# Two-layer transformer trunk with attention and convolutional gated feed-forward in Winograd form

A Trainium2 kernel in Tile, and a series of changes to it. Each change is traced through the code, then its result is given.

In the `ffn` products each fp32 operand is split into a float32r high part and a low part, and `mm3` accumulates three TensorE products per operand pair into one of eight PSUM banks. `Weights` loads raw pieces by DMA, all but the first six into `t4` slots; in order, `get` hands them out split into `t8` pairs and `take` hands them out raw. In `ffn` the blocks in `SEVEN` use seven half-size products over sums of weights and activations, while the other blocks use plain products. ScalarE and VectorE apply the convolution taps and the gate, GpSimd multiplies the two halves into `hc` and stores them in `hD`, and `down` consumes pairs of blocks together with the precomputed weight sums in `dT`. Generators advanced by `step` interleave weight preparation with the products; dependences between engines follow the tiles that are read and written, and tiles of one tag share 16 `t8` or 10 `t4` slots.

## The kernel

This version passes the check below. Parts that the changes do not touch are left out, as marked.

~~~python
import itertools
from contextlib import ExitStack
import concourse.bass as bass
import concourse.tile as tile
from concourse import mybir
from concourse.masks import make_identity
from concourse._compat import with_exitstack
F32 = mybir.dt.float32
F32R = mybir.dt.float32r
BF16 = mybir.dt.bfloat16
AF = mybir.ActivationFunctionType
ALU = mybir.AluOpType
D = 1024
T = 512
NB = 4
KD = D // 128
HD = 64
DFF = 2816
NF = DFF // 128
EPS = 1e-6
NEG = -1e30
BIG = 3.0e38
SEVEN = tuple(range(3, 19))
ND = NF // 2
WARM = 6, 3
HALVES = [(slice(0, 1024),), (slice(0, 512), slice(512, 1024))]
LAST = 3
FILL = 26
class Weights:
    def __init__(self, nc, new_raw, new_pair, pieces):
        self.nc, self.new_raw, self.new_pair, self.pieces = nc, new_raw, new_pair, pieces
        self.ahead, self.ahead_dma = 4, 2
        self.raw, self.ready, self.half_done = {}, {}, []
        self.kept, self.added = {}, set()
        self.n_dma = self.n_split = self.n_get = 0
    def load(self, n):
        while self.n_dma < min(n, len(self.pieces)):
# ... lines 38 to 41 left out
            self.n_dma += 1
    def high(self, minus=False):
        if self.n_split < len(self.pieces):
            self.load(self.n_split + 1 + self.ahead_dma)
            raw, pair = self.raw.pop(self.n_split), self.new_pair()
            for s in HALVES[self.n_split < 2]:
                self.nc.scalar.copy(pair[:, 0, s], raw[:, s])
            if minus:
                self.nc.scalar.activation(pair[:, 1], raw, AF.Copy, scale=-1.0)
            self.half_done.append((raw, pair))
    def low(self):
        if self.half_done:
            raw, pair = self.half_done.pop()
            for s in HALVES[self.n_split < 2]:
                self.nc.vector.tensor_tensor(pair[:, 1, s], raw[:, s], pair[:, 0, s].bitcast(F32), ALU.subtract)
            if self.n_split in self.kept:
                self.kept[self.n_split] = raw
            self.ready[self.n_split] = (pair[:, 0], pair[:, 1])
            self.n_split += 1
    def take(self, k):
        self.load(self.n_split + k + self.ahead_dma)
        raws = [self.raw.pop(self.n_split + i) for i in range(k)]
        self.n_split += k
        return raws
    def low_added(self):
        if self.half_done:
            raw, pair = self.half_done.pop()
            self.nc.gpsimd.dma_start(pair[:, 1], raw, accum_op=ALU.add)
            self.ready[self.n_split] = (pair[:, 0], pair[:, 1])
            self.n_split += 1
    def high_added(self):
        self.high(True)
        self.low_added()
    def split(self, n):
        while self.n_split < min(n, len(self.pieces)):
# ... lines 77 to 80 left out
            self.low()
    def get(self):
        self.n_get += 1
        self.split(self.n_get + self.ahead - 1)
        return self.ready.pop(self.n_get - 1)
@with_exitstack
def trunk_kernel(ctx, tc, x, norm_gains, w_qkv_a, w_o_a, w_q_b, w_o_b, kv_norm, w_kvf, b_f,
# ... lines 88 to 90 left out
    cst = ctx.enter_context(tc.tile_pool(name="cst", bufs=1))
    p8 = ctx.enter_context(tc.tile_pool(name="p8", bufs=16))
    p4 = ctx.enter_context(tc.tile_pool(name="p4", bufs=10))
    p2 = ctx.enter_context(tc.tile_pool(name="p2", bufs=8))
    sml = ctx.enter_context(tc.tile_pool(name="sml", bufs=6))
    psp = ctx.enter_context(tc.tile_pool(name="psp", bufs=8, space=bass.MemoryType.PSUM))
    def t8(shape, dt=F32, name="t8"):
        return p8.tile(shape, dt, tag="t8", name=name)
    def t4(shape, dt=F32, name="t4"):
        return p4.tile(shape, dt, tag="t4", name=name)
    def t2(shape, dt=F32, name="t2"):
        return p2.tile(shape, dt, tag="t2", name=name)
    def bank(shape, name="bank"):
        return psp.tile(shape, F32, tag="ps", name=name)
    def small(n, name):
        return sml.tile([128, n], F32, tag=name, name=name)
    xv, outv = x[0], out[0]
    def cols(w, k0, nk, c0, nc_):
        return w[k0 * 128:(k0 + nk) * 128, c0:c0 + nc_].rearrange("(k p) c -> p k c", p=128)
    wqkv = w_qkv_a[0]
    pieces = []
    def add(f):
        pieces.append(f)
    for g in range(3):
# ... lines 115 to 124 left out
        if g == 0:
            for s in range(2):
                add(lambda raw, s=s: [(raw.rearrange("p (k c) -> p k c", k=4),
                                       cols(wqkv, 4 * s, 4, 1536, 256))])
    for s in range(4):
        add(lambda raw, s=s: [(raw.rearrange("p (k c) -> p k c", k=2), cols(wqkv, 2 * s, 2, 1792, 512))])
    def add_rows(w, chunks):
        for kc in chunks:
            add(lambda raw, kc=kc: [(raw, w[kc * 128:(kc + 1) * 128, :])])
    def add_cols(w, c):
        add(lambda raw, c=c: [(raw.rearrange("p (k c) -> p k c", k=8), cols(w, 0, 8, c, 128))])
    def add_quarters(w, c, i):
        add(lambda raw: [(raw[:, q * 512:q * 512 + 512].rearrange("p (k c) -> p k c", k=4),
                          cols(w, 4 * i, 4, q * DFF + c * 128, 128)) for q in range(2)])
    starts = []
    dT = [tc.dram_tile([ND, 128, 2048], F32, name=f"dT{l}") for l in range(2)]
    def add_ffn(l):
        starts.append(len(pieces))
        for c in range(NF):
            if c in SEVEN:
                for i in range(2):
                    add_quarters(w_up[l], c, i)
            else:
                add_cols(w_up[l], c * 128)
                add_cols(w_up[l], DFF + c * 128)
        for j in range(ND):
            add(lambda raw, j=j: [(raw[:, 0:512], w_down[l][j * 256:j * 256 + 128, 0:512]),
                                  (raw[:, 512:1024], dT[l][j, :, 0:512])])
            add(lambda raw, j=j: [(raw, dT[l][j, :, 512:1536])])
        add_rows(w_down[l], range(1, NF, 2))
    add_rows(w_o_a[0], range(6))
    add_ffn(0)
    def values_cols(kc, hf):
        return cols(w_kvf, kc, 2, 1024 + hf * 512, 512)
    def by_two(raw):
        return raw.rearrange("p (k c) -> p k c", k=2)
    v0 = len(pieces)
    for s in range(4):
        add(lambda raw, s=s: [(by_two(raw), values_cols(2 * s, 0))])
    for c in range(4):
        add_cols(w_kvf, c * 128)
    for s in range(2):
        add(lambda raw, s=s: [(by_two(raw), values_cols(4 + 2 * s, 1))])
    for c in range(4, 7):
        add_cols(w_kvf, c * 128)
    add_cols(w_q_b[0], 0)
    add_cols(w_kvf, 7 * 128)
    for c in range(1, 8):
        add_cols(w_q_b[0], c * 128)
# ... lines 174 to 176 left out
    def new_raw(n):
        if n >= 6:
            return t4([128, 1024], name="wraw")
        if n % 2 == 0:
            early.append(t8([128, 2, 1024], name="wearly"))
        return early[-1][:, n % 2]
    W = Weights(nc, new_raw, lambda: t8([128, 2, 1024], F32R, name="w"), pieces)
# ... lines 184 to 186 left out
    h = cst.tile([128, NB, D], F32, name="h")
    H2 = (slice(0, 512), slice(512, 1024))
    def load_x(b, i):
        sp.dma_start(h[:, b, H2[i]], xv[b * 128:(b + 1) * 128, H2[i]])
    def load_gain(src, name):
        t = t4([128, D], name=name)
        sp.dma_start(t, bass.AP(tensor=src.tensor, offset=src.offset, ap=[[0, 128], [1, D]]))
        return t
# ... lines 195 to 197 left out
    eps_t = cst.tile([128, 1], F32, name="eps_t")
    dve.memset(eps_t, EPS)
    warm = bank([128, 512], name="warm")
    def warm_up(n):
        for i in range(n):
            pe.matmul(warm, zero[:, 0:128], zero, start=True, stop=True)
# ... lines 204 to 217 left out
    act.activation(sml.tile([128, 1], F32, tag="sd", name="warm"), eps_t, AF.Sqrt)
    ident = cst.tile([128, 128], F32, name="ident")
    make_identity(nc, ident)
    gain0 = sml.tile([128, 8], F32, tag="gain0", name="gain0", bufs=1)
# ... lines 222 to 225 left out
    mask0 = cst.tile([128, 256], F32, name="mask0")
    mask2 = cst.tile([128, 128], F32, name="mask2")
# ... lines 228 to 230 left out
    pool.affine_select(mask0[:, 128:256], mask0[:, 128:256], pattern=[[-1, 128]], compare_op=ALU.is_ge,
                       fill=NEG, base=0, channel_multiplier=1)
    def mm3(o, ah, al, bh, bl, first, last, shared=False):
        pe.matmul(o, ah, bh, start=first, stop=False, skip_group_check=shared)
        pe.matmul(o, ah, bl, start=False, stop=False, skip_group_check=shared)
        pe.matmul(o, al, bh, start=False, stop=last, skip_group_check=shared)
# ... lines 237 to 245 left out
    def normed(b, r, gain):
        xn = t4([128, D], name="xn")
        for s, g in zip(H2, gain):
            dve.scalar_tensor_tensor(xn[:, s], h[:, b, s], r, g, ALU.mult, ALU.mult)
        return xn
    def by_half(gain):
        return [gain[:, s] for s in H2]
    class Mix:
        def __init__(self, gain):
            self.gain, self.st = gain, {}
        def half(self, b, n, hf, o):
            self.part(b, n, o, H2[hf], n == 1)
        def part(self, b, n, o, s, last):
            if n == 0:
                self.st[b] = (small(2, "ss"), t4([128, D], name="mix"), small(1, "sd"), small(1, "vr"))
# ... lines 261 to 269 left out
            dve.tensor_tensor(m[:, s], o, self.gain[:, s], ALU.mult)
        def add(self, b, parts=(slice(0, D),), done=None):
            _, m, sd, _ = self.st.pop(b)
            r = small(1, "rs")
            dve.reciprocal(r, sd)
            for s in parts:
                dve.scalar_tensor_tensor(h[:, b, s], m[:, s], r, h[:, b, s], ALU.mult, ALU.add)
                if done is not None:
                    done(s)
    def new_xT(name):
        hi = [t8([128, 4, T], F32R, name=f"{name}h{i}") for i in range(2)]
        lo = [t8([128, 4, T], F32R, name=f"{name}l{i}") for i in range(2)]
        return hi, lo
    def transpose_in(b, xn, xT):
        pts = []
        for i in range(2):
            pt = bank([128, 4, 128], name="xt_ps")
            pts.append(pt)
            for k in range(4):
                pe.transpose(pt[:, k, :], xn[:, (4 * i + k) * 128:(4 * i + k + 1) * 128], ident)
            s = slice(b * 128, b * 128 + 128)
            hi, lo = xT[0][i], xT[1][i]
            act.copy(hi[:, :, s], pt)
            dve.tensor_tensor(lo[:, :, s], pt, hi[:, :, s].bitcast(F32), ALU.subtract)
        return pts
    def xs(xT, kc, s):
        return xT[0][kc // 4][:, kc % 4, s], xT[1][kc // 4][:, kc % 4, s]
    def feat_mm(w, xT, o, s):
        wh, wl = (t.rearrange("p (k c) -> p k c", k=8) for t in w)
        for kc in range(KD):
            bh, bl = xs(xT, kc, s)
            mm3(o[:, s], wh[:, kc, :], wl[:, kc, :], bh, bl, kc == 0, kc == KD - 1)
    ALL, LO, HI = slice(0, 512), slice(0, 256), slice(256, 512)
    class Proj:
        def __init__(self, KC, R, get_act):
            self.KC, self.R, self.get_act = KC, R, get_act
            self.w, self.banks, self.done = {}, {}, set()
        def weight(self, kc):
            while len(self.w) <= kc:
                self.w[len(self.w)] = W.get()
            return self.w[kc]
        def step(self, kc, b, hf):
            ah, al = self.get_act(kc)
            w = self.weight(kc)
            s = slice(b * 128, b * 128 + 128)
            if kc == 0:
                self.banks[b, hf] = bank([128, 512], name="acc")
            mm3(self.banks[b, hf], ah[:, s], al[:, s], w[0][:, H2[hf]], w[1][:, H2[hf]], kc == 0, kc == self.KC - 1)
        def both(self, kc, b):
            if (kc, b) not in self.done:
                self.done.add((kc, b))
                for hf in range(2):
                    self.step(kc, b, hf)
        def finish(self, bd, ahead, hook=None):
            n = self.KC - self.R
            if hook is None:
# ... lines 326 to 336 left out
            for b in range(NB):
                for hf in range(2):
                    for i in range(self.R):
                        if b == 0 and hf == 0:
                            W.ahead = ahead + self.R - i
                        self.step(n + i, b, hf)
                    bd.half(b, hf, hf, self.banks[b, hf])
            W.ahead = 4
    class Boundary:
        order = (0, 1, 2, 3)
        narrow = False
        def __init__(self, gain_mix, gain_next, name):
            self.mix, self.gain_next, self.name = Mix(gain_mix), gain_next, name
            self.xn, self.r = {}, {}
            self.xT = None
        def half(self, i, n, hf, o):
            b = self.order[i]
            self.mix.half(b, n, hf, o)
            if n == 0:
                if i >= 2:
                    self.transpose(self.order[i - 2])
                if i >= 1:
                    self.norm(self.order[i - 1])
            else:
                self.mix.add(b)
        def norm(self, b):
            self.r[b] = rstd_h(b)
            self.xn[b] = normed(b, self.r[b], by_half(self.gain_next))
        def transpose(self, b):
            if self.xT is None:
                self.xT = new_xT(self.name)
                self.low = t8([128, 2, 4, 256], name="xlow")
            pts = transpose_in(b, self.xn.pop(b), self.xT)
            s = slice(b % 2 * 128, b % 2 * 128 + 128)
            if b < 2:
                for i, pt in enumerate(pts):
                    act.copy(self.low[:, i, :, s], pt)
                return
            if b == 2:
                self.high = t8([128, 2, 4, 256], name="xsum")
            dve.tensor_tensor(self.high[:, 0, :, s], pts[0], self.low[:, 0, :, s], ALU.subtract)
            dve.tensor_tensor(self.high[:, 1, :, s], pts[1], self.high[:, 0, :, s], ALU.subtract)
        def sums(self):
            x, y = self.low, self.high
            dve.tensor_tensor(x[:, 0], x[:, 0], y[:, 1], ALU.subtract)
            dve.tensor_tensor(x[:, 1], x[:, 1], y[:, 1], ALU.subtract)
    class SharedBoundary(Boundary):
        order = (2, 3, 0, 1)
        def __init__(self, gain_mix, gains, name):
            super().__init__(gain_mix, None, name)
            self.gains = gains
        def half(self, i, n, hf, o):
            b = self.order[i]
            self.mix.half(b, n, hf, o)
            if (i, n) == (3, 0):
                self.transpose(self.order[1], lambda: self.norm(self.order[2]))
            elif n == 0 and i >= 1:
                self.norm(self.order[i - 1])
            if n == 1:
                self.mix.add(b)
            if (i, n) == (2, 1):
                self.transpose(self.order[0])
        def norm(self, b):
            self.r[b] = rstd_h(b)
            self.xn[b] = xn = t4([128, D], name="xn")
            dve.tensor_scalar(xn, h[:, b, :], self.r[b], None, ALU.mult)
        def transpose(self, b, later=None):
            if self.xT is None:
                self.xT = new_xT(self.name)
                self.nT = [t8([128, 4, T], name=f"nT{i}") for i in range(2)]
                self.kept = t8([128, 2, 2, 4, 128], name="xkept")
                self.xf = {}
            xn, s = self.xn.pop(b), slice(b * 128, b * 128 + 128)
            pts, xfs = [], []
            for i in range(2):
                pt = bank([128, 4, 128], name="xt_ps")
                for k in range(4):
                    pe.transpose(pt[:, k, :], xn[:, (4 * i + k) * 128:(4 * i + k + 1) * 128], ident)
                xf = self.kept[:, b - 2, i] if b >= 2 else t2([128, 4, 128], name="xf")
                dve.tensor_tensor(xf, pt, self.gains[:, 4 * i:4 * i + 4, None].to_broadcast([128, 4, 128]), ALU.mult)
                pts.append(pt)
                xfs.append(xf)
            for i, xf in enumerate(xfs):
                hi, lo = self.xT[0][i][:, :, s], self.xT[1][i][:, :, s]
                act.copy(hi, xf)
                dve.tensor_tensor(lo, xf, hi.bitcast(F32), ALU.subtract)
            if later is not None:
                later()
            for i, pt in enumerate(pts):
                act.copy(self.nT[i][:, :, s], pt)
            if b < 2:
                self.xf[b] = xfs
        def sums(self, b):
            (a21, a22), a11, a12 = self.xf[b], self.kept[:, b, 0], self.kept[:, b, 1]
            dve.tensor_tensor(a22, a21, a22, ALU.subtract)
# ... lines 432 to 434 left out
        def split_sum(self, t, src, dst):
            hi, lo = t[:, 0][dst], t[:, 1][dst]
            act.copy(hi, src)
            dve.tensor_tensor(lo, src, hi.bitcast(F32), ALU.subtract)
# ... lines 439 to 447 left out
        def split_late(self, i):
# ... lines 449 to 453 left out
            return t
        def second(self, xT, kc):
            n, g = self.nT[kc // 4][:, kc % 4, :], self.gains[:, 8 + kc:9 + kc]
            hi, lo = xs(xT, kc, ALL)
            act.activation(hi, n, AF.Identity, scale=g)
            dve.scalar_tensor_tensor(lo, n, g, hi.bitcast(F32), ALU.mult, ALU.subtract)
    class Final:
        order = (2, 3, 0, 1)
        narrow = True
        def __init__(self, gain_mix):
            self.mix = Mix(gain_mix)
        def out(self, b):
            self.mix.add(b, H2, lambda s: sp.dma_start(outv[b * 128:(b + 1) * 128, s], h[:, b, s]))
        def half(self, i, n, hf, o):
            self.mix.half(self.order[i], n, hf, o)
            if n and i != 2:
                self.out(self.order[i])
        def part(self, b, n, o, s):
            self.mix.part(b, n, o, s, n == 2)
            if n != 1:
                self.out(b if n else self.order[2])
    def first_products(bd, n):
        bd.norm(3)
        outs = [bank([128, T], name="first") for _ in range(n)]
        ws = []
        for i, o in enumerate(outs):
            ws.append(W.get())
            feat_mm(ws[i], bd.xT, o, LO)
            if i == 0:
                bd.transpose(2)
            if i == 2:
                bd.transpose(3)
        for w, o in zip(ws, outs):
            feat_mm(w, bd.xT, o, HI)
        return outs
    def load_conv(l):
        rows = t2([44, 4, 128], name="cv_rows")
        for j in range(3):
            sp.dma_start(rows[:, j, :], conv_w[l, j].rearrange("(c p) -> c p", p=128))
        sp.dma_start(rows[:, 3, :], conv_b[l].rearrange("(c p) -> c p", p=128))
        return rows
    def conv_columns(rows):
# ... lines 496 to 498 left out
        cp = sml.tile([128, 4, 44], F32, tag="conv", name="conv", bufs=2)
        dve.tensor_copy(cp, pc)
        return cp
    def down_sums(pairs, place, queue, lag, behind):
        live, n = [], len(pairs)
        for i in range(n + lag + behind):
            if i < n:
                l, j = pairs[i]
                a, b = place()
                live.append((a, b))
                r = w_down[l][j * 256:j * 256 + 256, :].rearrange("(c p) d -> c p d", p=128)
                sp.dma_start(a, r[0])
                sp.dma_start(b[:, 0:512], r[1, :, 512:1024])
                sp.dma_start(b[:, 512:1024], r[1, :, 0:512])
            if 0 <= i - lag < n:
                a, b = live[i - lag]
                dve.tensor_tensor(a[:, 0:512], a[:, 512:1024], a[:, 0:512], ALU.subtract)
                dve.tensor_tensor(a[:, 512:1024], b[:, 0:512], a[:, 512:1024], ALU.subtract)
                dve.tensor_tensor(b[:, 0:512], b[:, 0:512], a[:, 0:512], ALU.subtract)
                dve.tensor_tensor(b[:, 512:1024], b[:, 512:1024], b[:, 0:512], ALU.subtract)
            i -= lag + behind
            if i >= 0:
                l, j = pairs[i]
                for q, t in enumerate(live[i]):
                    queue[min(i, len(queue) - 1)].dma_start(dT[l][j, :, q * 1024:q * 1024 + 1024], t)
            yield
    def in_one():
        t = t8([128, 2, 1024], name="dsums")
        return t[:, 0], t[:, 1]
    def in_two():
        return [t4([128, 1024], name="dsums") for _ in range(2)]
    def ffn(l, bd, cp, nxt, ahead):
        hD = tc.dram_tile([NF, 128, T], F32, name="hD")
        sD = tc.dram_tile([ND, 128, 256], F32, name="sD")
        hc = {}
        def first_tap(bb, i, ps, ch):
            act.activation(bb[:, i, :], ps, AF.Identity, bias=cp[:, 3, ch:ch + 1], scale=cp[:, 2, ch:ch + 1])
        def other_taps(bb, i, ps, ch):
            for n in (1, 2):
                dve.scalar_tensor_tensor(bb[:, i, n:], ps[:, :T - n], cp[:, 2 - n, ch:ch + 1], bb[:, i, n:],
                                         ALU.mult, ALU.add)
        def taps(c, banks, between=None):
            bb = t4([128, 2, T], name="bb")
            for i, ch in ((0, c), (1, NF + c)):
                first_tap(bb, i, banks[i], ch)
                other_taps(bb, i, banks[i], ch)
                if i == 0 and between is not None:
                    between()
            return bb
        gated = []
        def product():
            if gated:
                c, bb = gated.pop()
                hc[c] = t2([128, T], name="hc")
                pool.tensor_tensor(hc[c], bb[:, 0, :], bb[:, 1, :], ALU.mult)
                if c - 1 in hc:
                    pool.dma_start(hD[c - 1], hc.pop(c - 1))
        def glu(c, bb):
            act.activation(bb[:, 0, :], bb[:, 0, :], AF.Gelu_apprx_tanh)
            gated.append((c, bb))
        def post(c, banks, between=None, bb=None):
            product()
            if bb is None:
                bb = taps(c, banks, between)
            else:
                first_tap(bb, 0, banks[0], c)
                other_taps(bb, 0, banks[0], c)
            glu(c, bb)
        xT = None
        XA, XB = [], []
        def split_sums():
            src = {"T1": bd.high[:, 0], "T2": bd.high[:, 1], "T3": bd.low[:, 0], "T4": bd.low[:, 1]}
            bd.low = bd.high = None
            for X, parts in ((XB, (("T2", HI), ("T4", LO))), (XA, (("T3", HI), ("T1", LO)))):
                X += [t8([128, 4, T], F32R, name="xsh"), t8([128, 4, T], F32R, name="xsl")]
                for name, s in parts:
                    t = src.pop(name)
                    act.copy(X[0][:, :, s], t)
                    dve.tensor_tensor(X[1][:, :, s], t, X[0][:, :, s].bitcast(F32), ALU.subtract)
                    del t
                    yield
        halves = {}
        def seven_weights(c):
            r0, r1 = W.take(2)
            a = t8([128, 2, 512], F32R, name="wa")
            act.copy(a[:, 0], r0[:, 0:512])
            yield
            act.activation(a[:, 1], r0[:, 0:512], AF.Copy, scale=-1.0)
            pool.dma_start(a[:, 1], r0[:, 0:512], accum_op=ALU.add)
            yield
            b = t8([128, 2, 1024], F32R, name="w")
            act.copy(b[:, 0], r1)
# ... lines 591 to 595 left out
            w["A12"], w["A22"] = (b[:, :, H].rearrange("p s (k c) -> p s k c", k=4) for H in H2)
            del a, b
            yield
            sb = t4([128, 1024], name="wsum")
            dve.tensor_tensor(r0[:, 0:512], r0[:, 512:1024], r0[:, 0:512], ALU.subtract)
            dve.tensor_tensor(sb.rearrange("p (q c) -> p q c", q=2), r0.rearrange("p (q c) -> p q c", q=2),
                              r1[:, None, 512:1024].to_broadcast([128, 2, 512]), ALU.add)
            u = t8([128, 2, 1024], F32R, name="w")
            act.copy(u[:, 0], sb)
            yield
            dve.tensor_tensor(r0[:, 512:1024], r1[:, 0:512], sb[:, 0:512], ALU.subtract)
            v = t8([128, 2, 1024], F32R, name="w")
            act.copy(v[:, 0], r0)
            del r1
            w["S2"], w["S1"] = (u[:, :, H].rearrange("p s (k c) -> p s k c", k=4) for H in H2)
            w["S3"], w["S4"] = (v[:, :, H].rearrange("p s (k c) -> p s k c", k=4) for H in H2)
            yield
            dve.tensor_tensor(u[:, 1], sb, u[:, 0].bitcast(F32), ALU.subtract)
            del u, sb
            yield
            dve.tensor_tensor(v[:, 1], r0, v[:, 0].bitcast(F32), ALU.subtract)
        def plain_weights(c):
            for _ in range(2):
                if c < NF - 2:
                    W.high_added()
                else:
                    W.high()
                    yield
                    W.low()
                if c < NF - 2:
                    yield
        gens = {}
        def step(c, n=1):
            if c >= NF or c < 0:
                return
            if c not in gens:
                gens[c] = (seven_weights if c in SEVEN else plain_weights)(c)
            for _ in range(n):
                next(gens[c], None)
        def prepare(c, part):
            n = c + 2
            if n < NF and n not in SEVEN:
                step(n, 2 if part == 0 and n < NF - 2 else 1)
        acts, one, two, raws, later2 = {}, {}, {}, {}, {}
        H = slice(0, 512), slice(512, 1024)
        a11, s1_, s3_, s2_ = (slice(i * 256, i * 256 + 256) for i in range(4))
        def pair_load(j):
            if j < ND:
                acts[j] = k = t8([128, 1024], name="dact")
                sp.dma_start(k[:, 0:512], hD[2 * j])
                sp.dma_start(k[:, s2_], hD[2 * j + 1, :, 256:512])
        def pair_sums(j):
            pair_load(j + 1)
            k = acts[j]
            dve.tensor_tensor(k[:, s3_], k[:, a11], k[:, s1_], ALU.subtract)
            dve.tensor_tensor(k[:, s1_], k[:, s1_], k[:, s2_], ALU.add)
            dve.tensor_tensor(k[:, s2_], k[:, s1_], k[:, a11], ALU.subtract)
            pool.dma_start(sD[j], k[:, s2_])
        def pair_highs(j):
            raws[j] = [*W.take(2), acts.pop(j)]
            one[j] = [t8([128, 2, 1024], F32R, name="w") for _ in range(3)]
            for w, r in zip(one[j], raws[j]):
                act.copy(w[:, 0], r)
        def pair_lows(j):
            parts = [*zip(one[j], raws.pop(j))]
            for w, r in (parts[2], parts[0], parts[1]):
                dve.tensor_tensor(w[:, 1], r, w[:, 0].bitcast(F32), ALU.subtract)
        def load_two(j):
            if j < ND:
                later2[j] = k, r4 = t4([128, 768], name="dact2"), t2([128, 512], name="dt4")
                sp.dma_start(k[:, 0:256], sD[j])
                sp.dma_start(k[:, 256:768], hD[2 * j + 1])
                sp.dma_start(r4, dT[l][j, :, 1536:2048])
        def pair_two(j):
            if j >= ND:
                return
            r1, = W.take(1)
# ... lines 673 to 685 left out
        db = {}
        def product_of(o, a, q, w, c, bp, first=False):
            s = slice(q * 256 + bp * 128, q * 256 + bp * 128 + 128)
            mm3(o, a[0][:, s], a[1][:, s], w[0][:, c], w[1][:, c], first, False, True)
# ... lines 690 to 705 left out
        def p_11(j, bp):
            product_of(db[bp, 0], two[j][0], 1, two[j][1], H[0], bp)
        def p_21(j, bp):
            product_of(db[bp + 2, 0], two[j][0], 2, two[j][2], H[0], bp)
        def p_12(j, bp, part=slice(0, 512)):
            product_of(db[bp, 1][:, part], two[j][0], 0, two[j][1], slice(512 + part.start, 512 + part.stop), bp)
        def p_1(j, bp):
            p_11(j, bp)
            p_12(j, bp)
        def run(steps):
            for _ in steps:
                pass
        def down(nxt, ahead):
# ... lines 719 to 756 left out
            for i, b in enumerate(nxt.order):
# ... lines 758 to 782 left out
                for j in last:
                    p_12(j, b)
                    if (i, j) == (NB - 1, last[1]) and getattr(nxt, "early", None):
                        nxt.early()
                nxt.half(i, 1, 1, db[b, 1])
        def half_mm(o, w, x, s, start):
            for k in range(4):
                mm3(o, w[:, 0, k, :], w[:, 1, k, :], x[0][:, k, s], x[1][:, k, s], start and k == 0, k == 3, True)
        def up(w, o, kcs):
            wh, wl = (t.rearrange("p (k c) -> p k c", k=8) for t in w)
            for kc in kcs:
                bh, bl = xs(xT, kc, ALL)
                mm3(o, wh[:, kc, :], wl[:, kc, :], bh, bl, kc == 0, kc == KD - 1)
        base = W.n_get
        S0 = SEVEN[0]
        W.ahead = 2 * S0 - 3
        first = first_products(bd, 4)
        xT = bd.xT
        W.ahead = 1
        W.split(base + 2 * S0)
        bd.sums()
        step(S0, 4)
        for _ in split_sums():
            pass
        step(S0, 2)
        post(0, first[0:2])
        step(S0, 2)
        post(1, first[2:4])
        del first
        begun = opened = half_taps = None
        before = None
        def prod(o, w, x, start=False):
            half_mm(o, w, x[0:2], x[2], start)
        def open_seven(c):
            banks = [bank([128, T], name="up") for _ in range(2)]
            prod(banks[0][:, HI], halves[c].pop("A11"), (xT[0][0], xT[1][0], LO), True)
            s1 = t2([128, 256], name="csum")
            act.copy(s1, banks[0][:, HI])
            return banks, s1
        for c in range(2, NF):
            if c == NF - 4:
                pair_load(0)
            if c == NF - 3:
                sums = down_sums([(l, ND - 1), (1, 8 + l)], in_one, [pool], 1, 0)
                next(sums)
            m, n = c + 1, c + 2
            if c in SEVEN:
                x21, x22 = [(xT[0][i], xT[1][i], s) for i, s in ((1, LO), (1, HI))]
                banks, s1 = opened
                opened = None
                w = halves.pop(c)
                W.n_get += 2
                o1, o2, o3, o4 = banks[0][:, LO], banks[0][:, HI], banks[1][:, LO], banks[1][:, HI]
                u2, s7 = (t2([128, 256], name="csum") for _ in range(2))
                prod(o2, w.pop("S2"), (*XB, HI))
                prod(o3, w.pop("S3"), (*XA, HI), True)
                product()
                bb = half_taps or t4([128, 2, T], name="bb")
                cb, prev = before
                for i, ch in ((1, NF + cb), (0, cb)):
                    if i == 0 or half_taps is None:
                        first_tap(bb, i, prev[i], ch)
                        other_taps(bb, i, prev[i], ch)
                half_taps = None
                step(n)
                act.copy(u2, o2)
                step(n)
                prod(o1, w.pop("A12"), x21)
                prod(o2, w.pop("S1"), (*XA, LO))
                glu(cb, bb)
                act.copy(s7, o3)
                if m in SEVEN:
                    step(m, 2)
                if n in SEVEN:
                    step(n)
                dve.tensor_tensor(o1, o1, s1, ALU.add)
                if m in SEVEN:
                    step(m)
                prod(o3, w.pop("A22"), (*XB, LO))
                dve.tensor_tensor(o4, o2, s7, ALU.add)
                dve.tensor_tensor(o3, o3, u2, ALU.add)
                if n in SEVEN:
                    step(n)
                half_taps = t4([128, 2, T], name="bb")
                first_tap(half_taps, 1, banks[1], NF + c)
                if m in SEVEN:
                    opened = open_seven(m)
                    step(m)
                else:
                    begun = W.get(), bank([128, T], name="up")
                    up(*begun, range(4))
                    step(n)
                other_taps(half_taps, 1, banks[1], NF + c)
                prod(o2, w.pop("S4"), x22)
            else:
                banks = [bank([128, T], name="up") for _ in range(2)]
                for s in range(2):
                    if s == 0 and begun:
                        w, banks[0] = begun
                        up(*begun, range(4, KD))
                        begun = None
                    else:
                        up(W.get(), banks[s], range(KD))
                    if c == NF - 2:
                        next(sums)
                    if s == 0 and before:
                        post(*before, (lambda: pair_lows(0)) if c == NF - 1 else None, half_taps)
                        half_taps = None
                        if c >= NF - 2:
                            pair_highs(c - NF + 2)
                            pair_sums(c - NF + 3)
                    if s == 0:
                        prepare(c, 0)
                        if m in SEVEN:
                            opened = open_seven(m)
                    prepare(c, 1 + s)
                    if n in SEVEN:
                        step(n, 2)
            before = c, banks
            if c == NF - 3:
                pair_sums(0)
        post(*before, lambda: pair_lows(1))
        pair_highs(2)
        pair_sums(3)
        pair_lows(2)
        product()
        pool.dma_start(hD[NF - 1], hc.pop(NF - 1))
        down(nxt, ahead)
        W.ahead = 4
    st0 = sml.tile([128, 4, 8], F32, tag="st0", name="st0", bufs=1)
    st = sml.tile([128, 3, 4, 8], F32, tag="st", name="st", bufs=1)
    xT = new_xT("xa")
    xP = new_xT("xp")
    xn = {}
    def by_fourth(a, spec="p k (l r) -> p k r l"):
        return a.rearrange(spec, r=4)
    r0 = sml.tile([128, 4], F32, tag="r0", name="r0", bufs=1)
    r1 = sml.tile([128, 4], F32, tag="r1", name="r1", bufs=1)
    rd = tc.dram_tile([T, 1], F32, name="rd")
    def scale_of(g, b):
        return (r1 if g else r0)[:, b:b + 1]
    def reorder(i, *blocks):
        for b in blocks:
            for part in range(2):
                src = by_fourth(xT[part][i][:, :, b * 128:b * 128 + 128])
                dst = xP[part][i].rearrange("p k (r l) -> p k r l", r=4)[:, :, :, b * 32:b * 32 + 32]
                pool.tensor_copy(dst, src.bitcast(F32))
    def ax(g, b, kc):
        return xs(xP if g else xT, kc, slice(b * 128, b * 128 + 128))
# ... lines 932 to 954 left out
    P = {}
    def softmax(g, b, hd, s, mask, p):
        keep = st[:, g, b] if g else st0[:, b]
        dve.tensor_tensor_reduce(p, s, mask, -0.125, BIG, ALU.add, ALU.min, keep[:, hd:hd + 1])
        act.activation(p, p, AF.Exp, bias=keep[:, hd:hd + 1], scale=-1.0, accum_out=keep[:, 4 + hd:5 + hd])
# ... lines 960 to 998 left out
    def stat_out():
        sp.dma_start(sd.rearrange("(b p) c -> p b c", p=128), st0)
    def stat_in():
        sp.dma_start(st[:, 0], sd.rearrange("(l r) c -> l r c", r=4))
    fac = {}
    def factors():
        m, l = st[:, :, :, 0:4], st[:, :, :, 4:8]
        mn = sml.tile([128, 4, 4], F32, tag="f_mn", name="f_mn", bufs=1)
        f = sml.tile([128, 3, 4, 4], F32, tag="f_f", name="f_f", bufs=1)
        w = sml.tile([128, 3, 4, 4], F32, tag="f_w", name="f_w", bufs=1)
# ... lines 1009 to 1040 left out
    OT = {}
    def weigh(g, pr):
        fb = bank([128, 4, 128], name="f_ps")
        for r in range(4):
            pe.transpose(fb[:, r, :], fac[g][:, r, 2 * pr:2 * pr + 2, :].rearrange("p h d -> p (h d)"), ident)
        t = ow[g, pr].rearrange("p (l r) -> p r l", r=4)
        dve.tensor_tensor(t, t, fb, ALU.mult)
    def combine(g, pr):
# ... lines 1049 to 1052 left out
        dve.tensor_tensor(OT[g][:, 1, pr, :], t, OT[g][:, 0, pr, :].bitcast(F32), ALU.subtract)
    def v_proj0(between):
        banks = []
        ws = [[t.rearrange("p (k c) -> p k c", k=4) for t in W.get()] for _ in range(2)]
# ... lines 1057 to 1071 left out
    def later(f, *a):
        return lambda: f(*a)
    L = later
# ... lines 1075 to 1093 left out
    def x0(b, i):
        transpose0(b, i)
        split0(b, i)
    def qk0(b, *pieces, between=None):
        if b not in qk_banks:
            qk_banks[b] = bank([128, T], name="qk_ps")
# ... lines 1100 to 1110 left out
    def rstd0(b):
        rstd_h(b, r0[:, b:b + 1])
# ... lines 1113 to 1132 left out
    same = cst.tile([128, 4], F32, name="same")
# ... lines 1134 to 1162 left out
    pool.dma_start(r1, rd.rearrange("(l r) o -> l (r o)", r=4))
    def wide_proj(g, name, post, between, late=None):
        banks = [bank([128, T], name=name) for _ in range(4)]
        for s in range(4):
# ... lines 1167 to 1224 left out
    gcol = sml.tile([128, 16], F32, tag="gcol", name="gcol", bufs=1)
# ... lines 1226 to 1237 left out
    wfg = sml.tile([128, 8, 32], F32, tag="wfg", name="wfg", bufs=1)
    pool.memset(wfg, 0.0)
    dve.tensor_tensor(wfg[:, :, 0:16], wf, gcol[:, 0:8, None].to_broadcast([128, 8, 16]), ALU.mult)
    bfc = sml.tile([128, 1], F32, tag="bfc", name="bfc", bufs=1)
# ... lines 1242 to 1251 left out
    def value_weight():
        return [t.rearrange("p (k c) -> p k c", k=2) for t in W.get()]
# ... lines 1254 to 1266 left out
    def key_parts(c):
        return [kst[c // 2][:, 2 * (c % 2) + i, :] for i in range(2)]
    def keys(c):
        o = bank([128, T], name="k_ps")
        feat_mm(W.get(), bd2.xT, o, ALL)
        keep_keys(c, o)
# ... lines 1273 to 1314 left out
    def keep_values(hf, b, o):
        if hf not in Vt:
            Vt[hf] = t8([128, 4, 512], name=f"Vt{hf}")
        (act.copy if b % 2 else dve.tensor_copy)(Vt[hf][:, b, :], o)
    cd = tc.dram_tile([16, T], F32, name="cd")
    xTq = [], []
    cks = {}
    def load_ck(j, queue=sp):
        t = t4([128, 2, T], name="ck")
        s = cd[2 * j:2 * j + 2, :]
        queue.dma_start(t, bass.AP(tensor=s.tensor, offset=s.offset, ap=[[0, 128], [T, 2], [1, T]]))
        cks[j] = t
# ... lines 1327 to 1337 left out
    def query_parts(j):
        return [qT[j // 2][:, j % 2, i, :] for i in range(2)]
# ... lines 1340 to 1345 left out
    def q_low(j):
        if j >= 8:
            return
        hi, lo = query_parts(j)
        dve.tensor_tensor(lo, qps.pop(j)[0], hi.bitcast(F32), ALU.subtract)
    first, second = bd2.order[:2], bd2.order[2:]
    gate = gates()
    def add_rows_to(raw, kc, hf):
        pool.dma_start(by_two(raw), values_cols(kc, hf), accum_op=ALU.add)
    def split_raw(raw):
        w = t8([128, 2, 1024], F32R, name="w")
        act.copy(w[:, 0], raw)
        dve.tensor_tensor(w[:, 1], raw, w[:, 0].bitcast(F32), ALU.subtract)
        return by_two(w[:, 0]), by_two(w[:, 1])
# ... lines 1360 to 1377 left out
    def key_half(c, half):
        if c not in ko:
            ko[c], kw[c] = bank([128, T], name="k_ps"), W.get()
        feat_mm(kw[c], bd2.xT, ko[c], half)
# ... lines 1382 to 1402 left out
    def sums_mm(o, S, w, s, bp):
        t = slice(bp * 128, bp * 128 + 128)
        for k in range(2):
            kc = 2 * s + k
            mm3(o, S[:, 0, kc, t], S[:, 1, kc, t], w[0][:, k, :], w[1][:, k, :], kc == 0, False, True)
# ... lines 1408 to 1492 left out
    cq = sml.tile([128, 4, 16], F32, tag="cq", name="cq", bufs=1)
# ... lines 1494 to 1571 left out
    def f_out_low(j):
        o, t = ops.pop(j), OTb[j // 2]
        dve.tensor_tensor(t[:, 1, j % 2, :], o, t[:, 0, j % 2, :].bitcast(F32), ALU.subtract)
# ... lines 1575 to 1603 left out
    M = len(pairs)
# ... lines 1605 to 1659 left out
_INS = ["x", "norm_gains", "w_qkv_a", "w_o_a", "w_q_b", "w_o_b", "kv_norm", "w_kvf", "b_f",
        "w_up", "conv_w", "conv_b", "w_down"]
_OUTS = [((1, 512, 1024), "float32")]
# ... lines 1663 to 1671 left out
def kernel(**inputs):
# ... lines 1673 to 1680 left out
    for name, a in vals:
        arrays[f"in_{name}_dram"] = a
        args.append(nc.dram_tensor(f"in_{name}_dram", a.shape, _mybir.dt.from_np(a.dtype), kind="ExternalInput").ap())
    for i, (shape, dtype) in enumerate(_OUTS):
        dt = _mybir.dt.from_np(_np.dtype(dtype))
        args.append(nc.dram_tensor(f"out_{i}_dram", shape, dt, kind="ExternalOutput").ap())
# ... lines 1687 to 1691 left out
~~~

## The check

Each version is built for the chip and then run in the instruction-level simulator with its race detector on. The run must end, and the outputs must be finite and agree with the reference within bounds. A version can fail by a data race (a PSUM bank conflict among them), a semaphore race, a deadlock, NaN or inf, wrong values, a read of memory that it has not written, or a refusal by the build. The simulator fills memory that was never written with NaN and refuses most reads of bytes that still belong to an earlier tile. Tile gives a tile its slot at its first write; tiles of one tag take their slots in the order in which the code first writes them, while other ready work may be reordered; a deadlock over slots is found when the kernel is built.

## Change 1, to the kernel above

This one passes the check and is taken as given; a later change starts from it.

~~~diff
--- before.py
+++ after.py
@@ -522,6 +522,23 @@
                 for q, t in enumerate(live[i]):
                     queue[min(i, len(queue) - 1)].dma_start(dT[l][j, :, q * 1024:q * 1024 + 1024], t)
             yield
+    def sums_beside(*pairs):
+        for l, j in pairs:
+            r = w_down[l][j * 256:j * 256 + 256, :].rearrange("(c p) (q d) -> c p q d", p=128, q=2)
+            out = dT[l][j].rearrange("p (q d) -> p q d", q=4)
+            for cols_ in (slice(0, 256), slice(256, 512)):
+                t = t4([128, 4, 256], name="dsums")
+                sp.dma_start(t[:, 0:2], r[0][:, :, cols_])
+                for q in range(2):
+                    sp.dma_start(t[:, 2 + q], r[1][:, 1 - q, cols_])
+                yield
+                dve.tensor_tensor(t[:, 0], t[:, 1], t[:, 0], ALU.subtract)
+                dve.tensor_tensor(t[:, 1], t[:, 2], t[:, 1], ALU.subtract)
+                yield
+                dve.tensor_tensor(t[:, 2], t[:, 2], t[:, 0], ALU.subtract)
+                dve.tensor_tensor(t[:, 3], t[:, 3], t[:, 2], ALU.subtract)
+                yield
+                sp.dma_start(out[:, :, cols_], t)
     def in_one():
         t = t8([128, 2, 1024], name="dsums")
         return t[:, 0], t[:, 1]
@@ -563,6 +580,8 @@
             else:
                 first_tap(bb, 0, banks[0], c)
                 other_taps(bb, 0, banks[0], c)
+                if between is not None:
+                    between()
             glu(c, bb)
         xT = None
         XA, XB = [], []
~~~

## Change 2, to the kernel above

~~~diff
--- before.py
+++ after.py
@@ -20,7 +20,7 @@
 EPS = 1e-6
 NEG = -1e30
 BIG = 3.0e38
-SEVEN = tuple(range(3, 19))
+SEVEN = tuple(range(3, 21))
 ND = NF // 2
 WARM = 6, 3
 HALVES = [(slice(0, 1024),), (slice(0, 512), slice(512, 1024))]
@@ -347,7 +347,7 @@
         narrow = False
         def __init__(self, gain_mix, gain_next, name):
             self.mix, self.gain_next, self.name = Mix(gain_mix), gain_next, name
-            self.xn, self.r = {}, {}
+            self.xn, self.r, self.pts = {}, {}, {}
             self.xT = None
         def half(self, i, n, hf, o):
             b = self.order[i]
@@ -357,6 +357,8 @@
                     self.transpose(self.order[i - 2])
                 if i >= 1:
                     self.norm(self.order[i - 1])
+                if i >= 2:
+                    self.keep(self.order[i - 2])
             else:
                 self.mix.add(b)
         def norm(self, b):
@@ -366,8 +368,9 @@
             if self.xT is None:
                 self.xT = new_xT(self.name)
                 self.low = t8([128, 2, 4, 256], name="xlow")
-            pts = transpose_in(b, self.xn.pop(b), self.xT)
-            s = slice(b % 2 * 128, b % 2 * 128 + 128)
+            self.pts[b] = transpose_in(b, self.xn.pop(b), self.xT)
+        def keep(self, b):
+            pts, s = self.pts.pop(b), slice(b % 2 * 128, b % 2 * 128 + 128)
             if b < 2:
                 for i, pt in enumerate(pts):
                     act.copy(self.low[:, i, :, s], pt)
@@ -481,8 +484,10 @@
             feat_mm(ws[i], bd.xT, o, LO)
             if i == 0:
                 bd.transpose(2)
+                bd.keep(2)
             if i == 2:
                 bd.transpose(3)
+                bd.keep(3)
         for w, o in zip(ws, outs):
             feat_mm(w, bd.xT, o, HI)
         return outs
@@ -521,6 +526,27 @@
                 l, j = pairs[i]
                 for q, t in enumerate(live[i]):
                     queue[min(i, len(queue) - 1)].dma_start(dT[l][j, :, q * 1024:q * 1024 + 1024], t)
+            yield
+    def sums_beside(*pairs):
+        yield
+        for l, j in pairs:
+            t = t8([128, 2, 1024], name="dsums")
+            a, b = t[:, 0], t[:, 1]
+            r = w_down[l][j * 256:j * 256 + 256, :].rearrange("(c p) d -> c p d", p=128)
+            sp.dma_start(a, r[0])
+            sp.dma_start(b[:, 0:512], r[1, :, 512:1024])
+            sp.dma_start(b[:, 512:1024], r[1, :, 0:512])
+            yield
+            dve.tensor_tensor(a[:, 0:512], a[:, 512:1024], a[:, 0:512], ALU.subtract)
+            yield
+            dve.tensor_tensor(a[:, 512:1024], b[:, 0:512], a[:, 512:1024], ALU.subtract)
+            yield
+            dve.tensor_tensor(b[:, 0:512], b[:, 0:512], a[:, 0:512], ALU.subtract)
+            yield
+            dve.tensor_tensor(b[:, 512:1024], b[:, 512:1024], b[:, 0:512], ALU.subtract)
+            yield
+            sp.dma_start(dT[l][j].rearrange("p (q d) -> p q d", q=2), t)
+            del t
             yield
     def in_one():
         t = t8([128, 2, 1024], name="dsums")
@@ -632,16 +658,12 @@
                 gens[c] = (seven_weights if c in SEVEN else plain_weights)(c)
             for _ in range(n):
                 next(gens[c], None)
-        def prepare(c, part):
-            n = c + 2
-            if n < NF and n not in SEVEN:
-                step(n, 2 if part == 0 and n < NF - 2 else 1)
         acts, one, two, raws, later2 = {}, {}, {}, {}, {}
         H = slice(0, 512), slice(512, 1024)
         a11, s1_, s3_, s2_ = (slice(i * 256, i * 256 + 256) for i in range(4))
         def pair_load(j):
             if j < ND:
-                acts[j] = k = t8([128, 1024], name="dact")
+                acts[j] = k = (t8 if j > 1 else t4)([128, 1024], name="dact")
                 sp.dma_start(k[:, 0:512], hD[2 * j])
                 sp.dma_start(k[:, s2_], hD[2 * j + 1, :, 256:512])
         def pair_sums(j):
@@ -804,13 +826,13 @@
         step(S0, 4)
         for _ in split_sums():
             pass
+        step(S0 + 1, 4)
         step(S0, 2)
         post(0, first[0:2])
         step(S0, 2)
-        post(1, first[2:4])
-        del first
         begun = opened = half_taps = None
-        before = None
+        beside = sums_beside((l, ND - 1), (1, 8 + l))
+        before = 1, first[2:4]
         def prod(o, w, x, start=False):
             half_mm(o, w, x[0:2], x[2], start)
         def open_seven(c):
@@ -853,12 +875,13 @@
                 act.copy(s7, o3)
                 if m in SEVEN:
                     step(m, 2)
-                if n in SEVEN:
-                    step(n)
+                next(beside, None)
                 dve.tensor_tensor(o1, o1, s1, ALU.add)
                 if m in SEVEN:
                     step(m)
                 prod(o3, w.pop("A22"), (*XB, LO))
+                if n in SEVEN:
+                    step(n)
                 dve.tensor_tensor(o4, o2, s7, ALU.add)
                 dve.tensor_tensor(o3, o3, u2, ALU.add)
                 if n in SEVEN:
@@ -871,7 +894,11 @@
                 else:
                     begun = W.get(), bank([128, T], name="up")
                     up(*begun, range(4))
-                    step(n)
+                    XA.clear()
+                    XB.clear()
+                    step(m)
+                    pair_highs(0)
+                    pair_sums(1)
                 other_taps(half_taps, 1, banks[1], NF + c)
                 prod(o2, w.pop("S4"), x22)
             else:
@@ -883,25 +910,21 @@
                         begun = None
                     else:
                         up(W.get(), banks[s], range(KD))
-                    if c == NF - 2:
-                        next(sums)
-                    if s == 0 and before:
+                    if s == 0 and m in SEVEN:
+                        opened = open_seven(m)
+                    if s == 0:
                         post(*before, (lambda: pair_lows(0)) if c == NF - 1 else None, half_taps)
                         half_taps = None
-                        if c >= NF - 2:
-                            pair_highs(c - NF + 2)
-                            pair_sums(c - NF + 3)
-                    if s == 0:
-                        prepare(c, 0)
-                        if m in SEVEN:
-                            opened = open_seven(m)
-                    prepare(c, 1 + s)
-                    if n in SEVEN:
-                        step(n, 2)
+                        if c == NF - 1:
+                            pair_highs(1)
+                    if n not in SEVEN:
+                        step(n, 2 - s)
             before = c, banks
             if c == NF - 3:
                 pair_sums(0)
-        post(*before, lambda: pair_lows(1))
+        pair_lows(1)
+        post(*before)
+        pair_sums(2)
         pair_highs(2)
         pair_sums(3)
         pair_lows(2)
~~~

The change extends `SEVEN` to 20, splits `keep` from `transpose`, and spreads the `dT` sums through `sums_beside`. Two things are to be checked: whether `pair_lows(0)`, passed to `post` together with `half_taps`, runs before products read the low halves in `one[0]`, and whether the `t8` and `t4` tiles find slots in their new order of first writes.

With `SEVEN = tuple(range(3, 21))`, block 20 takes the seven-product branch. It creates `half_taps` and calls `pair_highs(0)`, which puts three `[128, 2, 1024]` tiles into `one[0]` and copies only `w[:, 0]`. At c = 21 `post` receives `(lambda: pair_lows(0))` as `between` and `half_taps` as `bb`. Its arm for `bb is None` hands `between` on through `taps(c, banks, between)`. The other arm, now taken, runs `first_tap` and `other_taps` on half 0 and goes to `glu(c, bb)`. The lambda is dropped, so `w[:, 1]` stays unwritten in all three tiles.

The slots close. At `next(beside, None)`, `t8` holds four `xT` tiles, four of `XA` and `XB`, `b` and `v` of block c, four of block m, `a` of block n and `dsums`: 16. Block 19 ends with `acts[0]`, `acts[1]`, two `bb` tiles, three raw weights and the gain tile of `nxt` in `t4`: eight of ten.

The down products pass pair 0 through `product_of`, whose `mm3` reads `w[1][:, c]`. Those bytes still belong to an earlier tile of that `t8` slot; a chip would multiply stale low halves.

Verdict: it reads memory that it has not written, or goes out of bounds.

Result: the version read memory that it had not written, or went out of bounds.

~~~text
RuntimeError: Attempt to read data for sbuf tensor w_4712 (id: 469) accessed memory that's potentially conflicting with
  - w_4310 (line 98, id: 433)
~~~

## Change 3, on top of change 1

~~~diff
--- before.py
+++ after.py
@@ -20,7 +20,7 @@
 EPS = 1e-6
 NEG = -1e30
 BIG = 3.0e38
-SEVEN = tuple(range(3, 19))
+SEVEN = tuple(range(3, 21))
 ND = NF // 2
 WARM = 6, 3
 HALVES = [(slice(0, 1024),), (slice(0, 512), slice(512, 1024))]
@@ -145,8 +145,8 @@
                 for i in range(2):
                     add_quarters(w_up[l], c, i)
             else:
-                add_cols(w_up[l], c * 128)
-                add_cols(w_up[l], DFF + c * 128)
+                for q in (1, 0) if c + 1 in SEVEN else (0, 1):
+                    add_cols(w_up[l], q * DFF + c * 128)
         for j in range(ND):
             add(lambda raw, j=j: [(raw[:, 0:512], w_down[l][j * 256:j * 256 + 128, 0:512]),
                                   (raw[:, 512:1024], dT[l][j, :, 0:512])])
@@ -347,7 +347,7 @@
         narrow = False
         def __init__(self, gain_mix, gain_next, name):
             self.mix, self.gain_next, self.name = Mix(gain_mix), gain_next, name
-            self.xn, self.r = {}, {}
+            self.xn, self.r, self.pts = {}, {}, {}
             self.xT = None
         def half(self, i, n, hf, o):
             b = self.order[i]
@@ -357,6 +357,8 @@
                     self.transpose(self.order[i - 2])
                 if i >= 1:
                     self.norm(self.order[i - 1])
+                if i >= 2:
+                    self.keep(self.order[i - 2])
             else:
                 self.mix.add(b)
         def norm(self, b):
@@ -366,8 +368,9 @@
             if self.xT is None:
                 self.xT = new_xT(self.name)
                 self.low = t8([128, 2, 4, 256], name="xlow")
-            pts = transpose_in(b, self.xn.pop(b), self.xT)
-            s = slice(b % 2 * 128, b % 2 * 128 + 128)
+            self.pts[b] = transpose_in(b, self.xn.pop(b), self.xT)
+        def keep(self, b):
+            pts, s = self.pts.pop(b), slice(b % 2 * 128, b % 2 * 128 + 128)
             if b < 2:
                 for i, pt in enumerate(pts):
                     act.copy(self.low[:, i, :, s], pt)
@@ -481,8 +484,10 @@
             feat_mm(ws[i], bd.xT, o, LO)
             if i == 0:
                 bd.transpose(2)
+                bd.keep(2)
             if i == 2:
                 bd.transpose(3)
+                bd.keep(3)
         for w, o in zip(ws, outs):
             feat_mm(w, bd.xT, o, HI)
         return outs
@@ -677,7 +682,7 @@
                 act.copy(w[:, 0], r)
         def pair_lows(j):
             parts = [*zip(one[j], raws.pop(j))]
-            for w, r in (parts[2], parts[0], parts[1]):
+            for w, r in (parts[0], parts[2], parts[1]) if j == 2 else (parts[2], parts[0], parts[1]):
                 dve.tensor_tensor(w[:, 1], r, w[:, 0].bitcast(F32), ALU.subtract)
         def load_two(j):
             if j < ND:
@@ -823,13 +828,13 @@
         step(S0, 4)
         for _ in split_sums():
             pass
+        step(S0 + 1, 4)
         step(S0, 2)
         post(0, first[0:2])
         step(S0, 2)
-        post(1, first[2:4])
-        del first
         begun = opened = half_taps = None
-        before = None
+        beside = sums_beside((l, ND - 1), (1, 8 + l))
+        before = 1, first[2:4]
         def prod(o, w, x, start=False):
             half_mm(o, w, x[0:2], x[2], start)
         def open_seven(c):
@@ -841,9 +846,6 @@
         for c in range(2, NF):
             if c == NF - 4:
                 pair_load(0)
-            if c == NF - 3:
-                sums = down_sums([(l, ND - 1), (1, 8 + l)], in_one, [pool], 1, 0)
-                next(sums)
             m, n = c + 1, c + 2
             if c in SEVEN:
                 x21, x22 = [(xT[0][i], xT[1][i], s) for i, s in ((1, LO), (1, HI))]
@@ -863,9 +865,10 @@
                         first_tap(bb, i, prev[i], ch)
                         other_taps(bb, i, prev[i], ch)
                 half_taps = None
-                step(n)
+                if n in SEVEN:
+                    step(n)
                 act.copy(u2, o2)
-                step(n)
+                step(n, 1 if n in SEVEN else 2)
                 prod(o1, w.pop("A12"), x21)
                 prod(o2, w.pop("S1"), (*XA, LO))
                 glu(cb, bb)
@@ -874,6 +877,7 @@
                     step(m, 2)
                 if n in SEVEN:
                     step(n)
+                next(beside, None)
                 dve.tensor_tensor(o1, o1, s1, ALU.add)
                 if m in SEVEN:
                     step(m)
@@ -890,7 +894,11 @@
                 else:
                     begun = W.get(), bank([128, T], name="up")
                     up(*begun, range(4))
-                    step(n)
+                    XA.clear()
+                    XB.clear()
+                    step(m)
+                    pair_highs(0)
+                    pair_sums(1)
                 other_taps(half_taps, 1, banks[1], NF + c)
                 prod(o2, w.pop("S4"), x22)
             else:
@@ -901,29 +909,29 @@
                         up(*begun, range(4, KD))
                         begun = None
                     else:
-                        up(W.get(), banks[s], range(KD))
-                    if c == NF - 2:
-                        next(sums)
-                    if s == 0 and before:
+                        up(W.get(), banks[1 - s if m in SEVEN else s], range(KD))
+                    if s == 0 and m in SEVEN:
+                        opened = open_seven(m)
+                    if s == 0:
                         post(*before, (lambda: pair_lows(0)) if c == NF - 1 else None, half_taps)
                         half_taps = None
-                        if c >= NF - 2:
-                            pair_highs(c - NF + 2)
-                            pair_sums(c - NF + 3)
-                    if s == 0:
-                        prepare(c, 0)
-                        if m in SEVEN:
-                            opened = open_seven(m)
-                    prepare(c, 1 + s)
-                    if n in SEVEN:
-                        step(n, 2)
+                        if c == NF - 1:
+                            pair_highs(1)
+                    if n not in SEVEN:
+                        step(n, 2 - s)
+                    if s == 0 and m in SEVEN:
+                        half_taps = t4([128, 2, T], name="bb")
+                        first_tap(half_taps, 1, banks[1], NF + c)
+                        other_taps(half_taps, 1, banks[1], NF + c)
             before = c, banks
             if c == NF - 3:
                 pair_sums(0)
-        post(*before, lambda: pair_lows(1))
+        pair_lows(1)
+        post(*before)
+        pair_sums(2)
         pair_highs(2)
+        pair_lows(2)
         pair_sums(3)
-        pair_lows(2)
         product()
         pool.dma_start(hD[NF - 1], hc.pop(NF - 1))
         down(nxt, ahead)
~~~

The change extends `SEVEN` to 20, swaps the weight-column order for block 2, takes its taps early, and starts the `dT` sums sooner through `sums_beside`. Two things are to be checked: whether `banks[1 - s if m in SEVEN else s]` matches each weight from `W.get()` to its channel, and whether `pair_highs(0)` gets its `t8` slots once `XA` and `XB` are cleared.

`add_ffn` picks `(1, 0) if c + 1 in SEVEN else (0, 1)`. Block 2 is the only plain block followed by a member of `SEVEN`, so its first piece holds columns from DFF + 256 and its second those from 256. At c = 2, m is 3: s = 0 sends the first `W.get()` to `banks[1]`, s = 1 the second to `banks[0]`. DFF is 22 · 128 and NF is 22, so `first_tap(half_taps, 1, banks[1], NF + c)` uses the matching channel, and block 3 adds only half 0 from `prev[0]`. At c = 21, m is 22, the order is (0, 1), and `begun` fills `banks[0]`. Every weight meets its channel.

The last readers of `XA` and `XB` are block 20's `S1` and `A22` products, both ahead of `pair_highs(0)`. There `t8` holds four `xT` tiles, `v` for `S4`, two pairs of block 21, `acts[0]` and `acts[1]`: nine. `one[0]` adds three and `pair_sums(1)` loads `acts[2]`: 13 of 16. With `acts[0]`, blocks 18 and 19 ask for a seventeenth tile ahead of their `A22` product, but that product needs no later tile, so its `b` is released and the new tile only waits. `dsums` lies in `t4`, and blocks 3 to 20 resume `sums_beside` 18 times where 13 suffice.

Verdict: it passes the check.

Result: the version passed the check.

## Change 4, on top of change 3

~~~diff
--- before.py
+++ after.py
@@ -639,15 +639,11 @@
             yield
             dve.tensor_tensor(v[:, 1], r0, v[:, 0].bitcast(F32), ALU.subtract)
         def plain_weights(c):
-            for _ in range(2):
-                if c < NF - 2:
-                    W.high_added()
-                else:
-                    W.high()
-                    yield
-                    W.low()
-                if c < NF - 2:
-                    yield
+            W.high_added()
+            yield
+            W.high()
+            yield
+            W.low()
         gens = {}
         def step(c, n=1):
             if c >= NF or c < 0:
@@ -656,16 +652,12 @@
                 gens[c] = (seven_weights if c in SEVEN else plain_weights)(c)
             for _ in range(n):
                 next(gens[c], None)
-        def prepare(c, part):
-            n = c + 2
-            if n < NF and n not in SEVEN:
-                step(n, 2 if part == 0 and n < NF - 2 else 1)
         acts, one, two, raws, later2 = {}, {}, {}, {}, {}
         H = slice(0, 512), slice(512, 1024)
         a11, s1_, s3_, s2_ = (slice(i * 256, i * 256 + 256) for i in range(4))
         def pair_load(j):
             if j < ND:
-                acts[j] = k = t8([128, 1024], name="dact")
+                acts[j] = k = (t8 if j > 1 else t4)([128, 1024], name="dact")
                 sp.dma_start(k[:, 0:512], hD[2 * j])
                 sp.dma_start(k[:, s2_], hD[2 * j + 1, :, 256:512])
         def pair_sums(j):
~~~

The change makes `plain_weights` split its first piece with `W.high_added` and its second with `W.high` and `W.low`, and puts `acts[0]` and `acts[1]` in `t4`. Two things are to be checked: whether the remaining `step` calls finish both pieces before `W.get()` and `W.take` need them, and whether ten `t4` slots suffice without a circular wait.

`W.split(base + 2 * S0)` prepares blocks 0 to 2, so `plain_weights` serves block 21 alone. At c = 19, `step(n, 1 if n in SEVEN else 2)` resumes it twice: `W.high_added()` puts the first piece into `ready` and advances `n_split`, then `W.high()` opens the second. At c = 20, `begun = W.get(), bank([128, T], name="up")` pops the first piece. The following `step(m)` runs `W.low()`, which advances `n_split` again before `pair_highs(0)` calls `W.take(2)`. Both pieces are complete, and `take` starts at the first down piece.

At `next(beside, None)`, `t4` holds at most `r0` of block m, `r0` and `r1` of block n, two raws loaded ahead, `bb`, `wsum`, `dsums` and the gain tile of `nxt`: nine. A new `dsums` tile beside one still being stored makes ten. The thirteenth resume, in block 15, ends `sums_beside`; `acts[0]` arrives in block 18 and brings the eight others to nine. At `pair_highs(0)` there are two taken raws, two ahead, two `acts`, two `bb` tiles and the gain tile of `nxt`: nine. Each slot's last reader stands earlier in the code than its next tile, so no wait closes a circle.

Verdict: it passes the check.

Result: the version passed the check.

## Change 5, on top of change 3

~~~diff
--- before.py
+++ after.py
@@ -145,8 +145,8 @@
                 for i in range(2):
                     add_quarters(w_up[l], c, i)
             else:
-                for q in (1, 0) if c + 1 in SEVEN else (0, 1):
-                    add_cols(w_up[l], q * DFF + c * 128)
+                add_cols(w_up[l], c * 128)
+                add_cols(w_up[l], DFF + c * 128)
         for j in range(ND):
             add(lambda raw, j=j: [(raw[:, 0:512], w_down[l][j * 256:j * 256 + 128, 0:512]),
                                   (raw[:, 512:1024], dT[l][j, :, 0:512])])
@@ -639,15 +639,11 @@
             yield
             dve.tensor_tensor(v[:, 1], r0, v[:, 0].bitcast(F32), ALU.subtract)
         def plain_weights(c):
-            for _ in range(2):
-                if c < NF - 2:
-                    W.high_added()
-                else:
-                    W.high()
-                    yield
-                    W.low()
-                if c < NF - 2:
-                    yield
+            W.high_added()
+            yield
+            W.high()
+            yield
+            W.low()
         gens = {}
         def step(c, n=1):
             if c >= NF or c < 0:
@@ -656,16 +652,12 @@
                 gens[c] = (seven_weights if c in SEVEN else plain_weights)(c)
             for _ in range(n):
                 next(gens[c], None)
-        def prepare(c, part):
-            n = c + 2
-            if n < NF and n not in SEVEN:
-                step(n, 2 if part == 0 and n < NF - 2 else 1)
         acts, one, two, raws, later2 = {}, {}, {}, {}, {}
         H = slice(0, 512), slice(512, 1024)
         a11, s1_, s3_, s2_ = (slice(i * 256, i * 256 + 256) for i in range(4))
         def pair_load(j):
             if j < ND:
-                acts[j] = k = t8([128, 1024], name="dact")
+                acts[j] = k = (t8 if j > 1 else t4)([128, 1024], name="dact")
                 sp.dma_start(k[:, 0:512], hD[2 * j])
                 sp.dma_start(k[:, s2_], hD[2 * j + 1, :, 256:512])
         def pair_sums(j):
~~~

The change restores the first-then-second column order in `add_ffn`, makes `plain_weights` split its first piece with `W.high_added`, and moves `acts[0]` and `acts[1]` to `t4`. Two things are to be checked: whether block 2's weights from `W.get()` reach the `banks` entry whose taps use their channel, and whether the `t4` slots suffice for these tiles beside the raw weights and `bb`.

For block 2, `add_ffn` now adds `c * 128` first and `DFF + c * 128` second. The loop still has `up(W.get(), banks[1 - s if m in SEVEN else s], range(KD))`. At c = 2, m is 3, so s = 0 puts the product with columns from 256 into `banks[1]`, and s = 1 puts the one with columns from DFF + 256 into `banks[0]`. The taps go by bank index: `first_tap(half_taps, 1, banks[1], NF + c)` applies channel 24 to channel 2's columns, and block 3 applies channel 2 to `prev[0]`, which holds channel 24's. The two banks are exchanged against their taps.

The `t4` slots hold. At `next(beside, None)` three taken raws, two loaded ahead, `bb`, `wsum`, `dsums` and the gain tile of `nxt` make at most nine of ten. `sums_beside` ends in block 15, before `acts[0]` is loaded in block 18.

`glu` then applies `Gelu_apprx_tanh` to `bb[:, 0, :]`, the wrong column group with the wrong convolution, and the product goes to `hD[2]`. Both layers do this. Shapes agree and every byte read is written, so the output stays finite but 128 of the 2816 hidden features are wrong.

Verdict: it gives wrong values.

Result: the version gave wrong values.

~~~text
output 0 (1, 512, 1024): relative error 2.072e-01 (under 2e-2 is asked for); farthest at (0, 11, 1015): -1.0119487047195435 for -4.018479347229004
~~~

## Change 6, on top of change 3

~~~diff
--- before.py
+++ after.py
@@ -145,8 +145,8 @@
                 for i in range(2):
                     add_quarters(w_up[l], c, i)
             else:
-                for q in (1, 0) if c + 1 in SEVEN else (0, 1):
-                    add_cols(w_up[l], q * DFF + c * 128)
+                add_cols(w_up[l], c * 128)
+                add_cols(w_up[l], DFF + c * 128)
         for j in range(ND):
             add(lambda raw, j=j: [(raw[:, 0:512], w_down[l][j * 256:j * 256 + 128, 0:512]),
                                   (raw[:, 512:1024], dT[l][j, :, 0:512])])
@@ -528,22 +528,26 @@
                     queue[min(i, len(queue) - 1)].dma_start(dT[l][j, :, q * 1024:q * 1024 + 1024], t)
             yield
     def sums_beside(*pairs):
+        yield
         for l, j in pairs:
-            r = w_down[l][j * 256:j * 256 + 256, :].rearrange("(c p) (q d) -> c p q d", p=128, q=2)
-            out = dT[l][j].rearrange("p (q d) -> p q d", q=4)
-            for cols_ in (slice(0, 256), slice(256, 512)):
-                t = t4([128, 4, 256], name="dsums")
-                sp.dma_start(t[:, 0:2], r[0][:, :, cols_])
-                for q in range(2):
-                    sp.dma_start(t[:, 2 + q], r[1][:, 1 - q, cols_])
-                yield
-                dve.tensor_tensor(t[:, 0], t[:, 1], t[:, 0], ALU.subtract)
-                dve.tensor_tensor(t[:, 1], t[:, 2], t[:, 1], ALU.subtract)
-                yield
-                dve.tensor_tensor(t[:, 2], t[:, 2], t[:, 0], ALU.subtract)
-                dve.tensor_tensor(t[:, 3], t[:, 3], t[:, 2], ALU.subtract)
-                yield
-                sp.dma_start(out[:, :, cols_], t)
+            t = t8([128, 2, 1024], name="dsums")
+            a, b = t[:, 0], t[:, 1]
+            r = w_down[l][j * 256:j * 256 + 256, :].rearrange("(c p) d -> c p d", p=128)
+            sp.dma_start(a, r[0])
+            sp.dma_start(b[:, 0:512], r[1, :, 512:1024])
+            sp.dma_start(b[:, 512:1024], r[1, :, 0:512])
+            yield
+            dve.tensor_tensor(a[:, 0:512], a[:, 512:1024], a[:, 0:512], ALU.subtract)
+            yield
+            dve.tensor_tensor(a[:, 512:1024], b[:, 0:512], a[:, 512:1024], ALU.subtract)
+            yield
+            dve.tensor_tensor(b[:, 0:512], b[:, 0:512], a[:, 0:512], ALU.subtract)
+            yield
+            dve.tensor_tensor(b[:, 512:1024], b[:, 512:1024], b[:, 0:512], ALU.subtract)
+            yield
+            sp.dma_start(dT[l][j].rearrange("p (q d) -> p q d", q=2), t)
+            del t
+            yield
     def in_one():
         t = t8([128, 2, 1024], name="dsums")
         return t[:, 0], t[:, 1]
@@ -639,15 +643,11 @@
             yield
             dve.tensor_tensor(v[:, 1], r0, v[:, 0].bitcast(F32), ALU.subtract)
         def plain_weights(c):
-            for _ in range(2):
-                if c < NF - 2:
-                    W.high_added()
-                else:
-                    W.high()
-                    yield
-                    W.low()
-                if c < NF - 2:
-                    yield
+            W.high_added()
+            yield
+            W.high()
+            yield
+            W.low()
         gens = {}
         def step(c, n=1):
             if c >= NF or c < 0:
@@ -656,16 +656,12 @@
                 gens[c] = (seven_weights if c in SEVEN else plain_weights)(c)
             for _ in range(n):
                 next(gens[c], None)
-        def prepare(c, part):
-            n = c + 2
-            if n < NF and n not in SEVEN:
-                step(n, 2 if part == 0 and n < NF - 2 else 1)
         acts, one, two, raws, later2 = {}, {}, {}, {}, {}
         H = slice(0, 512), slice(512, 1024)
         a11, s1_, s3_, s2_ = (slice(i * 256, i * 256 + 256) for i in range(4))
         def pair_load(j):
             if j < ND:
-                acts[j] = k = t8([128, 1024], name="dact")
+                acts[j] = k = (t8 if j > 1 else t4)([128, 1024], name="dact")
                 sp.dma_start(k[:, 0:512], hD[2 * j])
                 sp.dma_start(k[:, s2_], hD[2 * j + 1, :, 256:512])
         def pair_sums(j):
@@ -682,7 +678,7 @@
                 act.copy(w[:, 0], r)
         def pair_lows(j):
             parts = [*zip(one[j], raws.pop(j))]
-            for w, r in (parts[0], parts[2], parts[1]) if j == 2 else (parts[2], parts[0], parts[1]):
+            for w, r in (parts[2], parts[0], parts[1]):
                 dve.tensor_tensor(w[:, 1], r, w[:, 0].bitcast(F32), ALU.subtract)
         def load_two(j):
             if j < ND:
@@ -875,13 +871,13 @@
                 act.copy(s7, o3)
                 if m in SEVEN:
                     step(m, 2)
-                if n in SEVEN:
-                    step(n)
                 next(beside, None)
                 dve.tensor_tensor(o1, o1, s1, ALU.add)
                 if m in SEVEN:
                     step(m)
                 prod(o3, w.pop("A22"), (*XB, LO))
+                if n in SEVEN:
+                    step(n)
                 dve.tensor_tensor(o4, o2, s7, ALU.add)
                 dve.tensor_tensor(o3, o3, u2, ALU.add)
                 if n in SEVEN:
@@ -909,7 +905,7 @@
                         up(*begun, range(4, KD))
                         begun = None
                     else:
-                        up(W.get(), banks[1 - s if m in SEVEN else s], range(KD))
+                        up(W.get(), banks[s], range(KD))
                     if s == 0 and m in SEVEN:
                         opened = open_seven(m)
                     if s == 0:
@@ -919,10 +915,6 @@
                             pair_highs(1)
                     if n not in SEVEN:
                         step(n, 2 - s)
-                    if s == 0 and m in SEVEN:
-                        half_taps = t4([128, 2, T], name="bb")
-                        first_tap(half_taps, 1, banks[1], NF + c)
-                        other_taps(half_taps, 1, banks[1], NF + c)
             before = c, banks
             if c == NF - 3:
                 pair_sums(0)
@@ -930,8 +922,8 @@
         post(*before)
         pair_sums(2)
         pair_highs(2)
+        pair_sums(3)
         pair_lows(2)
-        pair_sums(3)
         product()
         pool.dma_start(hD[NF - 1], hc.pop(NF - 1))
         down(nxt, ahead)
~~~

The change restores the column and bank order, drops block 2's early taps, gives `sums_beside` one `t8` tile per pair, shortens `plain_weights`, and moves `acts[0]` and `acts[1]` to `t4`. Two things are to be checked: whether `dsums` and the weight tiles share the `t8` slots without a circular wait, and whether `plain_weights` completes both pieces before `W.get()` and `pair_highs(0)`.

The first resume of `sums_beside`, in block 3, only reaches its opening `yield`; `dsums` tiles then live through blocks 4 to 9 and 10 to 15. At `next(beside, None)`, `t8` holds four `xT` tiles and four of `XA` and `XB`. Block c keeps `b` for `A22` and `v` for `S4`, block m has at most `a`, `b`, `u`, `v`, and block n, after two steps, has `a`. With `dsums` that is 16. The third step of block n creates its `b` and now stands after `prod(o3, w.pop("A22"), (*XB, LO))`, the last reader of block c's `b`. That product needs no later tile, and matmuls complete in program order, as the Trainium skill states in "TensorE: Matmul & The Clock Gate". The slot is released and no circle forms.

Only block 21 uses `plain_weights`. At c = 19 two resumes run `W.high_added()` and `W.high()`. At c = 20 `begun` gets the finished first piece, then `step(m)` runs `W.low()` ahead of `pair_highs(0)`. So `W.take(2)` starts at the first down piece, and block 21's second `W.get()` finds its weight in `ready`.

Verdict: it passes the check.

Result: the version passed the check.
